# A change to a kernel

A Trainium2 kernel in raw Bass. Each change is traced through the code before it is run; then its result is given, and at the end why.

## The inputs

From the reference program:

~~~python
D_MODEL = 1024
BATCH = 1
SEQ = 256
DEPTH = 1
GRID_W = 64
CTX_LEN = 256
N_MIXERS = 2
N_HEADS = 16
HEAD_DIM = D_MODEL // N_HEADS
NA_MAX_ROWS = 8
NA_COLS = 16
POOL_SIZES = (2, 4, 8, 16)
N_POOL_GROUPS = len(POOL_SIZES)
POOL_GROUP_DIM = D_MODEL // N_POOL_GROUPS
N_EXPERTS = 32
TOP_K = 4
D_EXPERT = D_MODEL
SWIGLU_LIMIT = 7.0
SWIGLU_ALPHA = 1.702
RMS_EPS = 1e-6
N_ATTN_LAYERS = (DEPTH + N_MIXERS - 1) // N_MIXERS
N_POOL_LAYERS = DEPTH // N_MIXERS
kernel_name = 'hybrid_natten_pool_moe_dit'
_drawn_inputs = setup_inputs
def setup_inputs(seed: int = 0) -> dict:
    key = jax.random.key(seed)
    ks = jax.random.split(key, 20)
    f32 = jnp.float32
    D = D_MODEL
    nrm = lambda k, shape, s: jax.random.normal(k, shape, f32) * s
    return {
        'x': nrm(ks[0], (BATCH, SEQ, D), 1.0),
        'c': nrm(ks[1], (BATCH, D), 1.0),
        'ctx': nrm(ks[2], (BATCH, CTX_LEN, D), 1.0),
        'c_ctx': nrm(ks[3], (D,), 1.0),
        'ada_w': nrm(ks[4], (DEPTH, D, 6 * D), 0.5 * D ** -0.5),
        'ada_b': nrm(ks[5], (DEPTH, 6 * D), 0.02),
        'norm_g': 1.0 + nrm(ks[6], (DEPTH, 4, D), 0.05),
        'na_w_qkv': nrm(ks[7], (N_ATTN_LAYERS, D, 3 * D), D ** -0.5),
        'na_w_o': nrm(ks[8], (N_ATTN_LAYERS, D, D), D ** -0.5),
        'na_rpb': nrm(ks[9], (N_ATTN_LAYERS, N_HEADS, 2 * NA_MAX_ROWS - 1, 2 * NA_COLS - 1), 0.1),
        'pool_w': nrm(ks[10], (N_POOL_LAYERS, N_POOL_GROUPS, POOL_GROUP_DIM, POOL_GROUP_DIM), POOL_GROUP_DIM ** -0.5),
        'pool_b': nrm(ks[11], (N_POOL_LAYERS, N_POOL_GROUPS, POOL_GROUP_DIM), 0.02),
        'pool_scale': 1.0 + nrm(ks[12], (N_POOL_LAYERS, D), 0.1),
        'moe_w_router': nrm(ks[13], (DEPTH, D, N_EXPERTS), D ** -0.5),
        'moe_b_router': nrm(ks[14], (DEPTH, N_EXPERTS), 0.01),
        'moe_w_up': nrm(ks[15], (DEPTH, N_EXPERTS, D, 2 * D_EXPERT), D ** -0.5),
        'moe_b_up': nrm(ks[16], (DEPTH, N_EXPERTS, 2 * D_EXPERT), 0.02),
        'moe_w_down': nrm(ks[17], (DEPTH, N_EXPERTS, D_EXPERT, D), D_EXPERT ** -0.5),
        'moe_b_down': nrm(ks[18], (DEPTH, N_EXPERTS, D), 0.02),
    }
def setup_inputs(seed=0):
    import zlib
    import numpy as np
    out = dict(_drawn_inputs(seed))
    spreads = {}
    factors = {'na_rpb': 4.332, 'moe_b_up': 8.0, 'moe_b_down': 8.0, 'moe_b_router': 2.778}
    for name, (base, spread) in spreads.items():
        noise = np.random.default_rng([zlib.crc32(name.encode()), seed]).standard_normal(out[name].shape)
        drawn = base * np.exp(spread * noise) if base else spread * noise
        out[name] = __import__('jax').numpy.asarray(drawn.astype(out[name].dtype))
    for name, factor in factors.items():
        out[name] = (out[name] * factor).astype(out[name].dtype)
    return out
~~~

## The kernel

This version passes the check below. Parts that the changes do not touch are left out, as marked.

~~~python
from contextlib import ExitStack
import concourse.bass as bass
import numpy as np
from concourse import mybir
from concourse.alu_op_type import AluOpType as ALU
F32 = mybir.dt.float32
F32R = mybir.dt.float32r
BF16 = mybir.dt.bfloat16
I32 = mybir.dt.int32
ACT = mybir.ActivationFunctionType
AX = mybir.AxisListType
P = 128
D = 1024
TOK = 256
CTX = 256
KC = D // P
HEADS, HD = 16, 64
GRID_W, ROWS, WIN = 64, 4, 16
# ... lines 19 to 26 stand in the diff
FIXED = len(PLACE_OF) - 1
NCOL = FIXED + 1 + MAX_EXTRA + 1
EPS = 1e-6
NEG = -1.0e30
NOT_A_LOGIT = -3.0e38
LIMIT, ALPHA = 7.0, 1.702
HALF = 512
RING = 12
ADA0, QK, VV, ADA1, ADA2, WO, EXP = 0, 8, 16, 20, 28, 36, 40
PER, UPS = 6, 4
BUFS = 8
BIAS_SLOTS, BIAS_ROWS = 10, 6
def build(nc, x, c, ctx_in, c_ctx, ada_w, ada_b, norm_g, w_qkv, w_o, rpb, w_router, b_router,
          w_up, b_up, w_down, b_down, out):
    with ExitStack() as st:
        def sb(name, shape, dt=F32):
            return st.enter_context(nc.sbuf_tensor(name, shape, dt))
# ... lines 44 to 49 left out
        bank = [pair[i // 2][:, i % 2, :] for i in range(8)]
# ... lines 51 to 68 left out
        h2 = q_mem[:, :].rearrange("p (t d) -> p t d", t=2)
# ... lines 70 to 72 left out
        xT = v_mem[:, 0:512].rearrange("p (j s) -> p j s", j=4)
# ... lines 74 to 77 left out
        aT = v_mem[:, 2560:3072].rearrange("p (j s) -> p j s", j=4)
        y_high, y_low = v_round[:, 3072:3584], hT_low_mem[:, 512:1024]
        combT = v_round[:, 3584:3840].rearrange("p (t s) -> p t s", t=2)
# ... lines 81 to 88 left out
        mod_high, mod = [], []
# ... lines 90 to 106 left out
        pick = pT_mem[:, 384:512].rearrange("p (t s) -> p t s", t=2)
        gT = pT_mem[0:E, 768:768 + TOK]
        comb = pT_mem[:, 512:768].rearrange("p (t a s) -> p t a s", t=2, a=2)
        w_high = [pT_high[:, :], gain_high[:, :]]
        ident = sb("ident", [P, P])
        ones = sb("ones", [P, P])
        before = sb("before", [P, P])
# ... lines 114 to 133 left out
        br = sb("br", [P, E])
        bup = q_mem[0:E, :]
        xe = hT_mem[:, 0:HALF]
        bup_parts = adab[:, 0:2, :].rearrange("p g n -> p (g n)").bitcast(BF16)[0:3 * E, :]
# ... lines 138 to 146 stand in the diff
        bsel = mod[1][0:3 * E, 640:640 + SLOTS // 2].bitcast(BF16)
        gate_slot = sb("gate_slot", [P, 1])
        rank_col = sb("rank_col", [P, 2, NCOL])
        gate_col = sb("gate_col", [P, 2, NCOL])
        block_no = sb("block_no", [E, NCOL])
        whose_i = sb("whose_i", [1, NCOL], I32)
        total_i = sb("total_i", [1, 1], I32)
        turn = sb("turn", [E, NCOL])
        turn_rank = sb("turn_rank", [E, NCOL])
        middle, last_one, number = sb("middle", [E, 1]), sb("last_one", [E, 1]), sb("number", [E, 1])
        slot_in = [sem(f"slot_in{i}") for i in range(RING)]
        expert_in = [sem(f"expert_in{j}") for j in range(PER)]
# ... lines 159 to 165 left out
        in_bdown, in_bup, out_done = sem("in_bdown"), sem("in_bup"), sem("out_done")
# ... lines 167 to 189 left out
        counts_done, blocks_ready, first_done = sem("counts_done"), sem("blocks_ready"), sem("first_done")
# ... lines 191 to 197 left out
        aT_low, aT_high, aT_dve, aT_act = sem("aT_low"), sem("aT_high"), sem("aT_dve"), sem("aT_act")
        y_ready, y_split, slot_gates = sem("y_ready"), sem("y_split"), sem("slot_gates")
        lin_done, y_done = sem("lin_done"), sem("y_done")
        heavy_ready, heavy_counted, over_ready = sem("heavy_ready"), sem("heavy_counted"), sem("over_ready")
        part_done, acc_done = sem("part_done"), sem("acc_done")
        gated, fin_ready = sem("gated"), sem("fin_ready")
        def chunk_here(eng, n):
            eng.wait_ge(slot_in[n % RING], 16 * (n // RING + 1))
        def expert_chunk_here(eng, p, j):
# ... lines 207 to 212 stand in the diff
                return kT_mem[:, :]
            if i == 1:
                return tokens[:, :, :].rearrange("p a d -> p (a d)")
            return ring[:, 2 * i - 4:2 * i - 2, :].rearrange("p s n -> p (s n)")
# ... lines 217 to 236 left out
        def load_bias(eng, h):
            s = h % BIAS_SLOTS
            for half in range(2):
                first = (h * RPB_ROWS + 5 - half) * RPB_COLS + 15 - (GRID_W - 1)
                src = bass.AP(rpb.tensor, first, [[1, GRID_W], [RPB_COLS, BIAS_ROWS], [1, GRID_W]])
                dst = bias[64 * half:64 * half + 64, s, :]
                eng.dma_start(dst.rearrange("p (i c) -> p i c", i=BIAS_ROWS), src).then_inc(in_bias[s], 16)
# ... lines 244 to 255 left out
        def _(sp):
# ... lines 257 to 272 left out
            def load(n):
                if n >= RING:
                    sp.wait_ge(ring_free, n - RING + 1)
                src = source(n)
                dst = wchunk(n)
                if len(src.shape) == 3:
                    dst = dst.rearrange("p (k n) -> p k n", k=2)
                sp.dma_start(dst, src).then_inc(slot_in[n % RING], 16)
            sp.dma_start(tokens[:, 0:2, :], token_rows(x)).then_inc(in_x, 16)
            for n in range(4):
                load(n)
            sp.dma_start(tokens[:, 2:4, :], token_rows(ctx_in)).then_inc(in_ctx, 16)
            for n in range(4, ADA1):
                load(n)
            sp.wait_ge(tr_done, 8)
            for h in range(BIAS_SLOTS):
                load_bias(sp, h)
            for n in range(ADA1, WO):
                load(n)
            for h in range(BIAS_SLOTS, HEADS):
                sp.wait_ge(bias_used, 2 * ((h - BIAS_SLOTS) // 2 + 1))
                load_bias(sp, h)
# ... lines 295 to 304 stand in the diff
                    sp.wait_ge(expert_in[j], 16 * p)
                    load_chunk(e, j, p)
            for j in range(2, PER):
                sp.wait_ge(ring_free, ADA2 + 2 * (j - 2) + 2)
                load_chunk(0, j, 0)
            sp.wait_ge(s_done, DUOS)
            load_chunk(0, 0, 0)
            sp.wait_ge(bias_used, DUOS)
            load_chunk(0, 1, 0)
            for j in range(2):
                sp.wait_ge(ring_free, WO + 2 * j + 2)
                sp.wait_ge(expert_in[j], 16)
                load_chunk(SECOND, j, 1)
            load_expert(SECOND, 1, range(2, PER))
            sp.wait_ge(tables_ready, 1)
# ... lines 320 to 322 left out
            last_block = number_of_blocks(sp)
            with sp.Fori(FIXED, last_block) as b:
                e = sp.value_load(whose_i[0:1, bass.ds(b, 1)], min_val=0, max_val=E - 1)
                for j in range(PER):
                    sp.wait_ge(ring_free, b * PER + (EXP + PER * (FIXED_PLACES - FIXED - 1) + j + 1))
                    load_chunk(e, j, FIXED_PLACES)
            for t in range(2):
                for i in range(2):
                    h = slice(HALF * i, HALF * i + HALF)
                    sp.wait_ge(fin_ready, 2 * t + (i + 1))
                    sp.dma_start(out[0][P * t:P * t + P, h], tmp[:, t, h]).then_inc(out_done, 16)
            sp.wait_ge(out_done, 64)
        @block.gpsimd
        def _(pool):
            g = nc.gpsimd
            n = 0
            g.memset(ones[:, :], 1.0).then_inc(pool_step, 1)
            g.memset(ident[:, :], 0.0).then_inc(pool_step, 1)
            g.memset(neghalf[:, :], -0.5).then_inc(consts, 1)
            g.iota(slot_no[:, :, :], [[0, 2], [1, SLOTS]], base=1, channel_multiplier=0,
                   allow_small_or_imprecise_dtypes=True).then_inc(consts, 1)
            pool.wait_ge(pool_step, 2)
            for j in range(4):
                pool.wait_ge(consts, 2 + j)
# ... lines 347 to 352 left out
            g.affine_select(out=ident[:, :], in_=ident[:, :], compare_op=ALU.not_equal, fill=1.0, base=0,
# ... lines 354 to 374 left out
            g.tensor_scalar(qcol[:, :], qcol[:, :], -float(WIN // 2), 0.0, ALU.add, ALU.max).then_inc(pool_step, 1)
            pool.wait_ge(pool_step, 6)
            g.tensor_scalar(qcol[:, :], qcol[:, :], float(GRID_W - WIN), 0.0, ALU.min, ALU.add).then_inc(pool_step, 1)
            pool.wait_ge(pool_step, 7)
            g.tensor_scalar(wmask[:, :], wmask[:, :], qcol[:, 0:1], None, ALU.subtract).then_inc(pool_step, 1)
            pool.wait_ge(pool_step, 8)
            g.tensor_scalar(wtmp[:, 0, :], wmask[:, :], 0.0, NEG, ALU.is_lt, ALU.mult).then_inc(pool_step, 1)
            g.tensor_scalar(wtmp[:, 1, :], wmask[:, :], float(WIN - 1), NEG, ALU.is_gt, ALU.mult).then_inc(pool_step, 1)
            pool.wait_ge(pool_step, 10)
            g.tensor_tensor(wmask[:, :], wtmp[:, 0, :], wtmp[:, 1, :], ALU.add).then_inc(pool_step, 1)
            pool.wait_ge(pool_step, 11)
            for j in range(4):
                pool.wait_ge(ctx_high, j + 1)
                g.tensor_tensor(hT_low[:, 2 * j:2 * j + 2, TOK:2 * TOK], hT[:, 2 * j:2 * j + 2, TOK:2 * TOK],
                                h_high[j][:, :, TOK:2 * TOK], ALU.subtract).then_inc(ctx_split, 1)
            def gain_row(i):
# ... lines 391 to 394 left out
                pool.dma_start(gain[:, :], norm_g[0][i:i + 1, :].to_broadcast([P, D])).then_inc(in_gain, 16)
            def mask_bias(h):
# ... lines 397 to 399 left out
                g.tensor_tensor(rows8, rows8, wmask[:, :].unsqueeze(1).to_broadcast([P, BIAS_ROWS, GRID_W]),
                                ALU.add).then_inc(bias_ready, 1)
# ... lines 402 to 404 left out
            for m in range(DUOS):
                pool.wait_ge(sum_inv, m + 1)
                for j in range(2):
                    pr = probs[2 * (m % 2) + j]
                    g.tensor_scalar(pr, pr, rinv[:, m % 2, j:j + 1], 1.0, ALU.mult, ALU.mult).then_inc(prob_ready, 1)
# ... lines 410 to 419 left out
        def _(sc):
# ... lines 421 to 507 left out
            sc.dma_start(bdown, b_down[0]).then_inc(in_bdown, 16)
# ... lines 509 to 533 left out
            def take_xT(b):
                sc.wait_ge(xeT_done, b + 1)
                s.activation(xT, bank[3][:, :].rearrange("p (j s) -> p j s", j=4), ACT.Copy).then_inc(xT_ready, 1)
            take_xe(0)
            sc.wait_ge(gT_done, 1)
            s.activation(gT, bank[7][0:E, 0:TOK], ACT.Copy).then_inc(gT_ready, 1)
            take_xT(0)
            sc.wait_ge(rT_done, 1)
            s.activation(rT, bank[7][0:E, 0:TOK], ACT.Copy).then_inc(rT_ready, 1)
            def block_step(b, is_first=False):
                sc.wait_ge(combT_done, b + 1)
                if not is_first:
                    sc.wait_ge(combT_ready, b)
                    sc.wait_ge(y_split, b)
                s.activation(comb_gates, bank[4][:, 0:TOK], ACT.Copy, accum_out=gate_slot[:, :]).then_inc(slot_gates, 1)
                sc.wait_ge(glu_ready, b + 1)
                s.activation(sig, glu, ACT.Sigmoid, scale=ALPHA).then_inc(sig_ready, 1)
                take_xe(b + 1)
                sc.wait_ge(aT_high, b + 1)
                s.activation(aT[:, 2:4, :], bank[4][:, 0:TOK].rearrange("p (j s) -> p j s", j=2),
                             ACT.Copy).then_inc(aT_act, 1)
                take_xT(b + 1)
                sc.wait_ge(y_done, b + 1)
                sc.wait_ge(slot_gates, b + 1)
                if not is_first:
                    sc.wait_ge(part_done, b * 4 + 4)
                s.activation(y_high, bank[2][:, :], ACT.Copy, scale=gate_slot[:, 0:1]).then_inc(y_ready, 1)
            block_step(0, is_first=True)
            last_block = number_of_blocks(sc)
            with sc.Fori(1, last_block) as b:
                block_step(b)
            for t in range(2):
                sc.wait_ge(acc_done, last_block * 4 + (2 * t + 2))
# ... lines 567 to 570 left out
        def _(ve):
            d = nc.vector
            steps = [0]
            def step(ins):
                ins.then_inc(dve_step, 1)
                steps[0] += 1
                ve.wait_ge(dve_step, steps[0])
# ... lines 578 to 580 left out
            d.tensor_tensor(csig, csig, crow, ALU.mult).then_inc(c_silu, 1)
            ve.wait_ge(pool_step, 2)
            ve.wait_ge(consts, 9)
            d.tensor_scalar(sel[:, 0, :], ones[:, :], 1.0, pmod[:, 0:1], ALU.subtract, ALU.is_equal)
            step(d.tensor_scalar(sel[:, 1, :], ones[:, :], pmod[:, 0:1], None, ALU.is_equal))
# ... lines 586 to 594 stand in the diff
                    if PLACE_OF[b] in TWICE:
                        end = b + 2
                        d.memset(turn[:, b:end], float(turns[PLACE_OF[b]]))
                    else:
                        while end <= FIXED and turns[PLACE_OF[end]] - end == turns[PLACE_OF[b]] - b:
                            end += 1
                        d.tensor_scalar(turn[:, b:end], block_no[:, b:end], float(turns[PLACE_OF[b]] - b), None, ALU.add)
                    b = end
                d.tensor_scalar(number[:, :], pmod[0:E, :], 1.0, None, ALU.add)
                d.tensor_scalar(last_one[:, :], pmod[0:E, :], float(SECOND), None, ALU.is_equal)
                step(d.tensor_scalar(middle[:, :], pmod[0:E, :], float(SECOND), None, ALU.is_lt))
# ... lines 606 to 610 left out
            def mean_squares(k, src, cols):
                d.tensor_scalar(ms[:, k, 0:cols], src, 1.0 / D, EPS, ALU.mult, ALU.add).then_inc(ms_ready, 1)
            for part in range(2):
                ve.wait_ge(ssq_ready, 2 * part + 2)
                mean_squares(part, ssq[:, 2 * part:2 * part + 2], 2)
                ve.wait_ge(rstd_ready, part + 1)
                for t in range(2 * part, 2 * part + 2):
                    d.tensor_scalar(tokens[:, t, :], tokens[:, t, :], rstd[:, part, t % 2:t % 2 + 1], None,
                                    ALU.mult).then_inc(mod_ready, 1)
            def take_rows(g):
# ... lines 621 to 626 left out
                rows = adab[:, g, :]
                d.tensor_tensor(rows, bank[b][:, :], rows, ALU.add).then_inc(rows_ready, 1)
# ... lines 629 to 631 left out
            cols = bank[1][:, :].rearrange("p (m j s) -> p m j s", m=4, j=4)
            gains = gcol[:, 0:KC].rearrange("p (j m) -> p m j", m=4)
            for part in range(2):
                d.scalar_tensor_tensor(scol[:, :, :, part], cols[:, :, 2:4, part], 1.0, gains, ALU.add, ALU.mult).then_inc(cols_ready, 1)
                d.tensor_copy(hcol[:, :, :, part], cols[:, :, 0:2, part]).then_inc(cols_ready, 1)
            ve.wait_ge(cols_ready, 4)
            ve.wait_ge(tr_act, 8)
            def modulate_even(part, chunks=range(0, KC, 2)):
                for k in chunks:
                    h = hT[:, k, TOK * part:TOK * part + TOK]
                    d.tensor_scalar(h, h, scol[:, k % 4, k // 4, part:part + 1], hcol[:, k % 4, k // 4, part:part + 1],
                                    ALU.mult, ALU.add).then_inc(mod_dve, 1)
            def split_x(j):
# ... lines 645 to 648 left out
                d.tensor_tensor(hT_low[:, 2 * j:2 * j + 2, 0:TOK], h, h_high[j][:, :, 0:TOK], ALU.subtract).then_inc(x_split, 1)
            def high_ctx(j):
                ve.wait_ge(mod_dve, 4 + j + 1)
                ve.wait_ge(mod_act, 4 + j + 1)
                d.tensor_copy(h_high[j][:, :, TOK:2 * TOK], hT[:, 2 * j:2 * j + 2, TOK:2 * TOK]).then_inc(ctx_high, 1)
            def split_weights(s):
# ... lines 655 to 660 left out
                slot, cols = step_columns(s)
                w = ring[:, slot, cols]
                step(d.tensor_copy(w_high[s % 2], w))
                d.tensor_tensor(ring_low[:, slot, cols], w, w_high[s % 2], ALU.subtract).then_inc(w_split, 1)
            def take_projections(what):
                for i in range(8 * what + 1, 8 * what + 8, 2):
                    proj_here(ve, i)
                    if what == 0:
                        d.tensor_scalar(by_row(qT[:, i, :]), backwards(bank[i % 8][:, 0:TOK]), HD ** -0.5, None, ALU.mult).then_inc(proj_dve, 1)
# ... lines 670 to 744 left out
            for i in range(2):
                ve.wait_ge(bc_done, 4 + i + 1)
                h = slice(HALF * i, HALF * i + HALF)
                d.scalar_tensor_tensor(scale2[:, h], bank[i][:, :], 1.0, gain[:, h], ALU.add, ALU.mult).then_inc(bc_dve, 1)
# ... lines 749 to 755 left out
            d.tensor_copy(bup_parts[2 * E:3 * E, :], bup).then_inc(bup_split, 1)
            ve.wait_ge(in_gain, 48)
            for i in range(2):
                ve.wait_ge(bc_done, 6 + i + 1)
                h = slice(HALF * i, HALF * i + HALF)
                d.tensor_tensor(gate2[:, h], bank[2 + i][:, :], gain[:, h], ALU.mult).then_inc(bc_dve, 1)
            logit, top, rest, gate_e, mask = (small[:, 2 * i:2 * i + 2, :] for i in (0, 1, 3, 4, 5))
            def choose(t):
# ... lines 764 to 768 left out
                d.tensor_scalar(nmax[:, 0, t:t + 1], top[:, t, 0:1], -1.0, None, ALU.mult).then_inc(exp_gate_in, 1)
# ... lines 770 to 774 left out
            for t in range(2):
                for i in range(2):
                    ve.wait_ge(ssq_ready, 5 + 3 * t + i)
                    h = slice(HALF * i, HALF * i + HALF)
                    d.tensor_tensor(tmp[:, t, h], bank[4 + 2 * t + i][:, :], gate1[:, h], ALU.mult).then_inc(mx_used, 1)
# ... lines 780 to 782 left out
                if t == 1:
                    ve.wait_ge(logit0_done, 1)
                    d.tensor_tensor(logit0, bank[3][:, 0:E], br[:, :], ALU.add).then_inc(logit0_ready, 1)
                ve.wait_ge(rstd_ready, 3 + 2 * t)
                d.scalar_tensor_tensor(x1[:, t, :], tmp[:, t, :], rstd[:, 2 + 2 * t, 0:1], x1[:, t, :],
                                       ALU.mult, ALU.add).then_inc(x1_ready, 1)
# ... lines 789 to 795 left out
                d.scalar_tensor_tensor(h2[:, t, :], h2[:, t, :], rstd[:, 3 + 2 * t, 0:1], shift2[:, :],
                                       ALU.mult, ALU.add).then_inc(h2_ready, 1)
            choose(1)
            ve.wait_ge(rank_done, 1)
            d.scalar_tensor_tensor(rank_e, bank[0][:, 0:2 * E].rearrange("p (t e) -> p t e", t=2), 1.0, mask, ALU.add,
                                   ALU.mult).then_inc(rank_ready, 1)
            ve.wait_ge(rank_ready, 1)
            def make_pick(ranks, b):
                for t in range(2):
                    ins = d.tensor_scalar(pick[:, t, :], slot_no[:, 0, :], ranks[:, t, bass.ds(b, 1)], None, ALU.is_equal)
                ins.then_inc(pick_ready, 1)
            def make_comb(ranks, gates, b):
                for t in range(2):
                    ins = d.tensor_scalar(comb[:, t, :, :], slot_no[:, :, :], ranks[:, t, bass.ds(b, 1)],
                                          gates[:, t, bass.ds(b, 1)], ALU.is_equal, ALU.mult)
                ins.then_inc(comb_ready, 1)
            def make_bsel(b):
                d.tensor_copy(bsel, owner3[:, bass.ds(b, 1)].to_broadcast([3 * E, SLOTS])).then_inc(bsel_ready, 1)
            make_pick(rank_e, 0)
            for t in range(2):
                ve.wait_ge(mask_ready, t + 1)
                ve.wait_ge(exp_gate, t + 1)
                step(d.tensor_tensor(gate_e[:, t, :], gate_e[:, t, :], mask[:, t, :], ALU.mult))
                step(d.tensor_reduce(top[:, t, 10:11], gate_e[:, t, :], AX.X, ALU.add))
                step(d.reciprocal(top[:, t, 11:12], top[:, t, 10:11]))
# ... lines 821 to 853 stand in the diff
            step(d.scalar_tensor_tensor(base_over, place, done, owner_over, ALU.add, ALU.mult))
            d.tensor_tensor(owner, owner_fixed, owner_over, ALU.add)
            step(d.scalar_tensor_tensor(base, base_over, -float(SLOTS), base_fixed, ALU.mult, ALU.add))
            d.tensor_copy(owner3[0:E, :], owner).then_inc(owner_ready, 1)
            for i in range(1, 3):
                ins = d.tensor_copy(owner3[E * i:E * i + E, :], owner)
            step(ins)
            ve.wait_ge(tables_done, 1)
            d.tensor_copy(whose_i[:, :], bank[6][0:1, 64:64 + NCOL])
            d.tensor_scalar(total_i[:, :], bank[6][0:1, 128:129], float(FIXED + 1), None, ALU.add)
            d.tensor_copy(rank_col[:, :, :], bank[5][:, 0:2 * NCOL].rearrange("p (t b) -> p t b", t=2))
            ins = d.tensor_copy(gate_col[:, :, :], bank[5][:, 2 * NCOL:4 * NCOL].rearrange("p (t b) -> p t b", t=2))
            ins.then_inc(tables_ready, 1)
            ve.wait_ge(tables_ready, 1)
            def add_part(t, b, is_first=False, banks=(6, 7)):
                ve.wait_ge(part_done, b * 4 + (2 * t + 2))
# ... lines 870 to 885 stand in the diff
                d.tensor_scalar(glu, bank[0][:, :], LIMIT, None, ALU.min).then_inc(glu_ready, 1)
                ve.wait_ge(glu_ready, b + 1)
                ve.wait_ge(sig_ready, b + 1)
                d.tensor_tensor(glu, glu, sig, ALU.mult).then_inc(pre_ready, 1)
                ve.wait_ge(lin_done, b + 1)
                d.tensor_scalar(lin, bank[1][:, :], LIMIT, -LIMIT, ALU.min, ALU.max).then_inc(lin_ready, 1)
                ve.wait_ge(pre_ready, b + 1)
                ve.wait_ge(lin_ready, b + 1)
                d.scalar_tensor_tensor(act, lin, 1.0, glu, ALU.add, ALU.mult).then_inc(act_ready, 1)
                ve.wait_ge(aT_low, b + 1)
                d.tensor_copy(aT[:, 0:2, :], bank[5][:, 0:TOK].rearrange("p (j s) -> p j s", j=2)).then_inc(aT_dve, 1)
                make_bsel(b + 1)
                make_comb(rank_col, gate_col, b + 1)
# ... lines 899 to 906 stand in the diff
                ve.wait_ge(acc_done, last_block * 4 + (2 * t + 2))
                d.tensor_tensor(tmp[:, t, :], acc[:, t, :], gate2[:, :], ALU.mult).then_inc(gated, 1)
            def last_mean(t):
                ve.wait_ge(ssq_ready, 11 + t)
                mean_squares(6 + t, ssq4[:, t:t + 1], 1)
            def finish(t):
                ve.wait_ge(gated, t + 1)
                ve.wait_ge(rstd_ready, 7 + t)
                for i in range(2):
                    h = slice(HALF * i, HALF * i + HALF)
                    d.scalar_tensor_tensor(tmp[:, t, h], tmp[:, t, h], rstd[:, 6 + t, 0:1], x1[:, t, h],
                                           ALU.mult, ALU.add).then_inc(fin_ready, 1)
# ... lines 919 to 927 left out
        def _(pe):
            mm, tr = nc.tensor.matmul, nc.tensor.transpose
# ... lines 930 to 933 left out
            tr(bank[1][:, 0:2 * KC], csig, ident[0:2 * KC, 0:2 * KC]).then_inc(c_T, 1)
# ... lines 935 to 967 left out
            for s in range(24):
# ... lines 969 to 974 left out
                slot, cols = step_columns(s)
                w_parts = ring_low[:, slot, cols], w_high[s % 2], w_high[s % 2]
                h_parts = h_high[k // 2][:, k % 2, :], h_high[k // 2][:, k % 2, :], hT_low[:, k, :]
                for i in range(8):
# ... lines 979 to 981 left out
                    for part, (w, h) in enumerate(zip(w_parts, h_parts)):
                        if what < 2:
                            cols = TOK * (what + 1)
                            out_, left, right = bank[i][:, 0:cols], w[:, P * i:P * i + P], h[:, 0:cols]
                        else:
                            t, j = i // 2, i % 2
                            out_, left, right = bank[i][:, :], h[:, P * t:P * t + P], w[:, HALF * j:HALF * j + HALF]
# ... lines 989 to 1055 left out
            tr(bank[7][:, 0:2 * KC], ada_rows[:, :], ident[0:2 * KC, 0:2 * KC]).then_inc(colsT_done, 1)
# ... lines 1057 to 1072 left out
            mm(bank[3][:, 0:E], ones[:, :], wr_sum, start=True, stop=True).then_inc(logit0_done, 1)
            for t in range(2):
# ... lines 1075 to 1087 left out
                for half in range(2):
                    pe.wait_ge(x1T_ready, 2 * t + half + 1)
                    for j in range(4):
                        k = 4 * half + j
                        last = mm(bank[4 + 2 * t][32 * j:32 * j + 32, 0:P], wr2[:, k, :], x1T[:, k, P * t:P * t + P],
                                  start=half == 0, stop=half == 1)
                last.then_inc(part_logit_done, 1)
                pe.wait_ge(part_logit_ready, t + 1)
                mm(bank[5 + 2 * t][:, 0:E], part_logit[:, t, :], ident4, start=True, stop=True).then_inc(logit_done, 1)
            mask = small[:, 10:12, :]
            pe.wait_ge(mask_ready, 1)
            mm(bank[0][:, 0:E], before[:, :], mask[:, 0, :], start=True, stop=True)
            mm(bank[0][:, E:2 * E], ones[:, :], mask[:, 0, :], start=True, stop=False)
            idle_products(bank[4], 6)
            pe.wait_ge(mask_ready, 2)
            mm(bank[0][:, E:2 * E], before[:, :], mask[:, 1, :], start=False, stop=True).then_inc(rank_done, 1)
# ... lines 1104 to 1120 stand in the diff
            gather(0)
            for t in range(2):
                last = mm(bank[6][0:E, 0:1], mask[:, t, :], ones[:, 0:1], start=t == 0, stop=t == 1)
            last.then_inc(counts_done, 1)
            pe.wait_ge(gates_ready, 2)
            for t in range(2):
                last = tr(bank[7][0:E, P * t:P * t + P], gate_e2[:, t, :], ident[:, :])
            last.then_inc(gT_done, 1)
            transpose_xe(0)
            pe.wait_ge(rank_ready, 1)
            pe.wait_ge(gT_ready, 1)
# ... lines 1132 to 1143 stand in the diff
                mm(bank[6][0:1, 64:64 + NCOL], pmod[0:E, 0:1], owner, start=True, stop=True)
                mm(bank[6][0:1, 128:129], over, ones[0:E, 0:1], start=True, stop=True)
                for t in range(2):
                    mm(bank[5][:, NCOL * t:NCOL * t + NCOL], rT[:, P * t:P * t + P], owner, start=True, stop=False)
                    mm(bank[5][:, NCOL * t:NCOL * t + NCOL], ones[0:E, :], base, start=False, stop=True)
# ... lines 1149 to 1184 stand in the diff
                def chunk_arrived(j):
                    if not is_again:
                        expert_chunk_here(pe, place_no, j)
                def up_chunk(j):
# ... lines 1189 to 1201 left out
                if is_first:
                    count_extra()
                else:
                    pe.wait_ge(y_split, b)
                    pe.wait_ge(combT_ready, b)
                    combine(0, b)
                up_chunk(1)
                if is_first:
                    make_tables()
                else:
# ... lines 1212 to 1225 stand in the diff
                up(0, KC - 1).then_inc(glu_done, 1)
                up(1, KC - 2)
                up(1, KC - 1).then_inc(lin_done, 1)
# ... lines 1229 to 1240 stand in the diff
                for k in range(KC):
                    half, j = k // 4, k % 4
# ... lines 1243 to 1251 stand in the diff
            def is_fixed(b):
                return isinstance(b, int)
            pe.wait_ge(bup_split, 1)
            for b in range(FIXED):
                p = PLACE_OF[b]
                block_step(b, p, is_first=b == 0, is_again=b > 0 and PLACE_OF[b - 1] == p, is_last=PLACE_OF[b + 1] != p)
            last_block = number_of_blocks(pe)
            with pe.Fori(FIXED, last_block) as b:
                block_step(b, FIXED_PLACES)
            pe.wait_ge(y_split, last_block)
            pe.wait_ge(combT_ready, last_block)
            combine(0, last_block, LAST_BANKS[0])
# ... lines 1264 to 1279 left out
~~~

## The check

Each version is built for the chip and then run in the instruction-level simulator with its race detector on. The run must end, and the outputs must be finite and agree with the reference within bounds. A version can fail by a data race, a semaphore race, a deadlock, NaN or inf, wrong values, a read of memory that it has not written, or a refusal by the build. The simulator fills memory that was never written with NaN and refuses most reads of bytes that still belong to an earlier tile. The race detector takes semaphore waits and drains, with what follows from them, as order. Queue order serves between TensorE's matmuls and transposes, except in the row-tile case below; on another engine it does not order a compute instruction's write after an earlier compute instruction's read, whatever the distance. It also counts as data races, when nothing orders them, two engines on one PSUM bank and 32-partition quadrant, reads included; two matmuls from different row tiles of one tiling mode into one bank and quadrant; and two Pool instructions in which different Q7 cores both read or both write the same 16 partitions, the cores being counted from each operand's start partition. A wait on an engine's compute instruction covers its earlier compute instructions. Most reads of SBUF or PSUM bytes last written under another tensor's name are refused, padding included.

## Change 1, to the kernel above

~~~diff
--- before.py
+++ after.py
@@ -19,8 +19,11 @@
 RPB_ROWS, RPB_COLS = 15, 31
 E, TOPK = 32, 4
 SLOTS = 64
-MAX_EXTRA = (TOK * TOPK) // SLOTS - 1
 TWICE = (6, 14, 22)
+HALVES = (2, 4, 9, 11, 17, 19, 26, 28)
+HALF_SLOTS = SLOTS // 2
+SMALL_SHARE = TOK * TOPK * len(HALVES) // (E - 2)
+MAX_EXTRA = SMALL_SHARE // (HALF_SLOTS + 1) + (TOK * TOPK - SMALL_SHARE) // (SLOTS + 1) + 1
 SECOND = E - 1
 FIXED_PLACES = E - 1
 PLACE_OF = [p for p in range(FIXED_PLACES) for _ in range(2 if p in TWICE else 1)] + [FIXED_PLACES]
@@ -138,9 +141,11 @@
         bup_part = hT_mem[0:E, 2048:3072].bitcast(BF16)
         bdown = extra[0:E, 2048:3072]
         rank_e, gate_e2 = small[:, 6:8, :], small[:, 4:6, :]
-        rT, blocks, first = mod[1][0:E, 0:TOK], mod[1][0:E, 256:260], mod[1][0:E, 260:261]
-        heavy, my_turn, twice, over, done = (mod[1][0:E, a:a + 1] for a in range(264, 269))
-        light_turn, heavy_lead, chosen_turn, upto, extra_blocks = (mod[1][0:E, a:a + 1] for a in range(272, 277))
+        rT, count, first = mod[1][0:E, 0:TOK], mod[1][0:E, 259:260], mod[1][0:E, 260:261]
+        classes = mod[1][0:E, 264:266]
+        heavy, small_one, my_turn, twice, over, done = (mod[1][0:E, a:a + 1] for a in range(264, 270))
+        middle_turn, heavy_lead, chosen_turn, upto, left, small_lead, at_half = (mod[1][0:E, a:a + 1] for a in range(272, 279))
+        more = mod[1][0:E, 280:283]
         owner_fixed, owner_over, base_over, base_fixed = (mod[1][0:E, a:a + NCOL] for a in (704, 768, 832, 896))
         owner, base, place, inside = (mod[1][0:E, a:a + NCOL] for a in (320, 384, 448, 512))
         owner3 = mod[1][0:3 * E, 576:576 + NCOL]
@@ -207,6 +212,9 @@
             eng.wait_ge(expert_in[j], p * 16 + 16)
         def slot_of(n):
             return (n + 8) % RING
+        def tiles(b):
+            rows = HALF_SLOTS if isinstance(b, int) and b < FIXED and PLACE_OF[b] in HALVES else SLOTS
+            return P // rows, rows, D * rows // P
         def expert_chunk(p, j):
             i = (PER * p + j) % BUFS
             if i == 0:
@@ -295,10 +303,15 @@
             for n in range(WO, EXP):
                 load(n)
             up_2k = w_up[0].rearrange("e (j p k) n -> e j p (k n)", p=P, k=2)
-            down_4k = w_down[0].rearrange("e (j p k) n -> e j p (k n)", p=P, k=4)
+            down_4k = w_down[0].rearrange("e (j u p k) n -> e j p u (k n)", u=2, p=P, k=2)
             def load_chunk(e, j, p):
-                src = (up_2k[bass.ds(e, 1), j] if j < UPS else down_4k[bass.ds(e, 1), j - UPS])
-                sp.dma_start(expert_chunk(p, j), src.rearrange("a p n -> (a p) n")).then_inc(expert_in[j], 16)
+                dst = expert_chunk(p, j)
+                if j < UPS:
+                    src = up_2k[bass.ds(e, 1), j].rearrange("a p n -> (a p) n")
+                else:
+                    src = down_4k[bass.ds(e, 1), j - UPS].rearrange("a p u n -> (a p) u n")
+                    dst = dst.rearrange("p (u n) -> p u n", u=2)
+                sp.dma_start(dst, src).then_inc(expert_in[j], 16)
             def load_expert(e, p, chunks=range(PER)):
                 for j in chunks:
                     sp.wait_ge(ring_free, EXP + PER * p + j - BUFS + 1)
@@ -586,9 +599,8 @@
             def make_turns():
                 d.memset(turn[:, FIXED + 1:NCOL], -1.0)
                 d.memset(turn_rank[:, :], 0.0)
-                lights = [p for p in range(2, E) if p not in TWICE]
-                turns = {0: 0, 1: 1} | {p: 2 + i for i, p in enumerate(TWICE)} | {
-                    p: 2 + len(TWICE) + i for i, p in enumerate(lights)}
+                middles = [p for p in range(2, E) if p not in TWICE and p not in HALVES]
+                turns = {0: 0, 1: 1} | {p: 2 + i for i, p in enumerate(list(TWICE) + middles + list(HALVES))}
                 b = 0
                 while b <= FIXED:
                     end = b + 1
@@ -821,33 +833,40 @@
                 d.tensor_scalar(gate_e2[:, t, :], gate_e[:, t, :], top[:, t, 11:12], None, ALU.mult).then_inc(gates_ready, 1)
             ve.wait_ge(gates_ready, 2)
             ve.wait_ge(counts_done, 1)
-            step(d.tensor_copy(blocks[:, 3:4], bank[6][0:E, 0:1]))
-            d.tensor_scalar(heavy, blocks[:, 3:4], float(SLOTS), middle[:, 0:1], ALU.is_gt, ALU.mult).then_inc(heavy_ready, 1)
-            step(d.tensor_scalar(blocks[:, 0:1], blocks[:, 3:4], float(SLOTS), 1.0, ALU.is_gt, ALU.add))
-            step(d.tensor_scalar(blocks[:, 1:2], blocks[:, 3:4], float(2 * SLOTS), blocks[:, 0:1], ALU.is_gt, ALU.add))
-            step(d.tensor_scalar(blocks[:, 2:3], blocks[:, 3:4], float(3 * SLOTS), blocks[:, 1:2], ALU.is_gt, ALU.add))
+            step(d.tensor_copy(count, bank[6][0:E, 0:1]))
+            d.tensor_scalar(small_one, count, float(HALF_SLOTS), middle[:, 0:1], ALU.is_le, ALU.mult).then_inc(heavy_ready, 1)
+            d.tensor_scalar(heavy, count, float(SLOTS), middle[:, 0:1], ALU.is_gt, ALU.mult).then_inc(heavy_ready, 1)
             make_comb(rank_e, gate_e2, 0)
             for i in range(3):
                 ins = d.tensor_scalar(owner3[E * i:E * i + E, 0:1], pmod[E * i:E * i + E, 0:1], 0.0, None, ALU.is_equal)
             step(ins)
             make_bsel(0)
             ve.wait_ge(heavy_counted, 1)
-            heavies_before, heavies = bank[6][0:E, 8:9], bank[6][0:E, 9:10]
-            step(d.tensor_scalar(light_turn, heavies, number[:, 0:1], None, ALU.add))
-            step(d.tensor_tensor(light_turn, light_turn, heavies_before, ALU.subtract))
-            step(d.scalar_tensor_tensor(heavy_lead, heavies_before, 2.0, light_turn, ALU.add, ALU.subtract))
-            step(d.scalar_tensor_tensor(chosen_turn, heavy_lead, heavy, light_turn, ALU.mult, ALU.add))
+            heavies_before, smalls_before, heavies, smalls = (bank[6][0:E, a:a + 1] for a in range(8, 12))
+            step(d.tensor_scalar(middle_turn, heavies, number[:, 0:1], None, ALU.add))
+            step(d.tensor_tensor(middle_turn, middle_turn, heavies_before, ALU.subtract))
+            step(d.tensor_tensor(middle_turn, middle_turn, smalls_before, ALU.subtract))
+            step(d.tensor_copy(small_lead, smalls_before))
+            step(d.tensor_tensor(small_lead, small_lead, smalls, ALU.subtract))
+            d.scalar_tensor_tensor(small_lead, small_lead, float(E), middle_turn, ALU.add, ALU.subtract)
+            step(d.scalar_tensor_tensor(heavy_lead, heavies_before, 2.0, middle_turn, ALU.add, ALU.subtract))
+            step(d.scalar_tensor_tensor(chosen_turn, heavy_lead, heavy, middle_turn, ALU.mult, ALU.add))
+            step(d.scalar_tensor_tensor(chosen_turn, small_lead, small_one, chosen_turn, ALU.mult, ALU.add))
             step(d.tensor_scalar(my_turn, chosen_turn, middle[:, 0:1], last_one[:, 0:1], ALU.mult, ALU.add))
+            d.tensor_scalar(at_half, my_turn, float(E - len(HALVES)), -0.5, ALU.is_ge, ALU.mult)
             step(d.tensor_scalar(upto, my_turn, float(1 + len(TWICE)), None, ALU.is_le))
             step(d.scalar_tensor_tensor(twice, my_turn, 2.0, upto, ALU.is_ge, ALU.mult))
-            step(d.scalar_tensor_tensor(extra_blocks, blocks[:, 2:3], -1.0, twice, ALU.add, ALU.subtract))
-            d.tensor_scalar(over, extra_blocks, 0.0, None, ALU.max).then_inc(over_ready, 1)
-            d.tensor_scalar(done, twice, 1.0, None, ALU.add)
+            step(d.scalar_tensor_tensor(done, twice, 1.0, at_half, ALU.add, ALU.add))
+            step(d.scalar_tensor_tensor(left, done, -float(SLOTS), count, ALU.mult, ALU.add))
+            step(d.tensor_scalar(more[:, 0:1], left, 0.0, None, ALU.is_gt))
+            step(d.scalar_tensor_tensor(more[:, 1:2], left, float(SLOTS), more[:, 0:1], ALU.is_gt, ALU.add))
+            step(d.scalar_tensor_tensor(more[:, 2:3], left, float(2 * SLOTS), more[:, 1:2], ALU.is_gt, ALU.add))
+            d.scalar_tensor_tensor(over, left, float(3 * SLOTS), more[:, 2:3], ALU.is_gt, ALU.add).then_inc(over_ready, 1)
             step(d.tensor_scalar(owner_fixed, turn[:, :], my_turn, None, ALU.is_equal))
             step(d.tensor_tensor(base_fixed, owner_fixed, turn_rank[:, :], ALU.mult))
             ve.wait_ge(first_done, 1)
             ve.wait_ge(over_ready, 1)
-            step(d.tensor_copy(first, bank[6][0:E, 10:11]))
+            step(d.tensor_copy(first, bank[6][0:E, 12:13]))
             step(d.tensor_scalar(place, block_no[:, :], -float(FIXED + 1), first, ALU.add, ALU.subtract))
             step(d.tensor_scalar(inside, place, over, None, ALU.is_lt))
             step(d.scalar_tensor_tensor(owner_over, place, 0.0, inside, ALU.is_ge, ALU.mult))
@@ -870,16 +889,17 @@
                 for n in range(2):
                     dst = acc[:, t, HALF * n:HALF * n + HALF]
                     if is_first:
-                        d.tensor_copy(dst, bank[banks[n]][:, :]).then_inc(acc_done, 1)
+                        d.tensor_copy(dst, bank[banks[n]][:, :]).then_inc(acc_done, 1 + (4 if (t, n) == (0, 0) else 0))
                     else:
                         d.tensor_tensor(dst, dst, bank[banks[n]][:, :], ALU.add).then_inc(acc_done, 1)
-            def block_step(b, is_first=False):
+            def block_step(b, is_first=False, is_second=False):
                 ve.wait_ge(gather_done, b + 1)
                 make_pick(rank_col, b + 1)
+                if not (is_first or is_second):
+                    ve.wait_ge(acc_done, b * 4)
                 if not is_first:
-                    ve.wait_ge(acc_done, b * 4)
-                add_part(0, b, is_first)
-                add_part(1, b, is_first)
+                    add_part(0, b, is_second)
+                    add_part(1, b, is_second)
                 ve.wait_ge(slot_gates, b + 1)
                 d.tensor_scalar(combT, comb_gates.rearrange("p (t s) -> p t s", t=2), 0.0, None, ALU.is_gt).then_inc(combT_ready, 1)
                 ve.wait_ge(glu_done, b + 1)
@@ -899,8 +919,9 @@
                 ve.wait_ge(y_ready, b + 1)
                 d.scalar_tensor_tensor(y_low, bank[2][:, :], gate_slot[:, 0:1], y_high, ALU.mult, ALU.subtract).then_inc(y_split, 1)
             block_step(0, is_first=True)
+            block_step(1, is_second=True)
             last_block = number_of_blocks(ve)
-            with ve.Fori(1, last_block) as b:
+            with ve.Fori(2, last_block) as b:
                 block_step(b)
             ve.wait_ge(acc_done, last_block * 4)
             def gate_rows(t):
@@ -1104,17 +1125,18 @@
             idle_products(bank[4], 3)
             pe.wait_ge(h2_ready, 2)
             def gather(b, frees=False):
+                parts, rows, cols = tiles(b)
                 pe.wait_ge(pick_ready, b + 1)
                 for t in range(2):
-                    for n in range(2):
-                        last = mm(bank[3][64 * n:64 * n + 64, :], pick[:, t, :], h2[:, t, HALF * n:HALF * n + HALF],
+                    for n in range(parts):
+                        last = mm(bank[3][rows * n:rows * n + rows, 0:cols], pick[:, t, 0:rows], h2[:, t, cols * n:cols * n + cols],
                                   start=t == 0, stop=t == 1)
                         if (t, n) == (0, 0) and frees:
                             last.then_inc(ring_free, 1)
                 last.then_inc(gather_done, 1)
             def transpose_xe(b):
                 pe.wait_ge(xe_ready, b + 1)
-                for j in range(4):
+                for j in range(KC // tiles(b)[0]):
                     c0 = 2 * P * (j // 2) + j % 2
                     last = tr(bank[3][:, P * j:P * j + P], xe[:, c0:c0 + 2 * P - 1:2], ident[:, :])
                 last.then_inc(xeT_done, 1)
@@ -1132,12 +1154,12 @@
             for t in range(2):
                 last = tr(bank[7][0:E, P * t:P * t + P], rank_e[:, t, :], ident[:, :])
             last.then_inc(rT_done, 1)
-            pe.wait_ge(heavy_ready, 1)
-            mm(bank[6][0:E, 8:9], before[0:E, 0:E], heavy, start=True, stop=True)
-            mm(bank[6][0:E, 9:10], ones[0:E, 0:E], heavy, start=True, stop=True).then_inc(heavy_counted, 1)
+            pe.wait_ge(heavy_ready, 2)
+            mm(bank[6][0:E, 8:10], before[0:E, 0:E], classes, start=True, stop=True)
+            mm(bank[6][0:E, 10:12], ones[0:E, 0:E], classes, start=True, stop=True).then_inc(heavy_counted, 1)
             def count_extra():
                 pe.wait_ge(over_ready, 1)
-                mm(bank[6][0:E, 10:11], before[0:E, 0:E], over, start=True, stop=True).then_inc(first_done, 1)
+                mm(bank[6][0:E, 12:13], before[0:E, 0:E], over, start=True, stop=True).then_inc(first_done, 1)
             def make_tables():
                 pe.wait_ge(owner_ready, 1)
                 pe.wait_ge(rT_ready, 1)
@@ -1149,36 +1171,42 @@
                 for t in range(2):
                     last = mm(bank[5][:, NCOL * (2 + t):NCOL * (3 + t)], gT[:, P * t:P * t + P], owner, start=True, stop=True)
                 last.then_inc(tables_done, 1)
-            def start_sums(t):
-                pe.wait_ge(in_bdown, 16)
-                if t == 0:
+            def combine(t, b, banks=(6, 7)):
+                parts, rows, cols = tiles(b - 1)
+                per_bank = parts // 2
+                is_start = isinstance(b, int) and b == 1
+                if banks == (6, 7) and not (is_start and t == 0):
+                    pe.wait_ge(acc_done, b * 4 + 2 * t)
+                if is_start:
+                    pe.wait_ge(in_bdown, 16)
                     pe.wait_ge(tables_ready, 1)
-                else:
-                    pe.wait_ge(acc_done, 2)
-                for n in range(2):
-                    mm(bank[6 + n][:, :], gT[:, P * t:P * t + P], bdown[:, HALF * n:HALF * n + HALF],
-                       start=True, stop=True).then_inc(part_done, 1)
-            def combine(t, b, banks=(6, 7)):
-                if banks == (6, 7):
-                    pe.wait_ge(acc_done, b * 4 + 2 * t)
-                for n in range(2):
-                    mm(bank[banks[n]][:, :], combT[64 * n:64 * n + 64, t, :], y_high[64 * n:64 * n + 64, :],
-                       start=True, stop=False)
-                for n in range(2):
-                    mm(bank[banks[n]][:, :], combT[64 * n:64 * n + 64, t, :], y_low[64 * n:64 * n + 64, :],
-                       start=False, stop=True).then_inc(part_done, 1)
+                    for n in range(2):
+                        mm(bank[banks[n]][:, :], gT[:, P * t:P * t + P], bdown[:, HALF * n:HALF * n + HALF],
+                           start=True, stop=False)
+                for turn_no in range(per_bank):
+                    for part in (y_high, y_low):
+                        for n in range(turn_no, parts, per_bank):
+                            c0 = cols * turn_no
+                            last = mm(bank[banks[n // per_bank]][:, c0:c0 + cols], combT[rows * n:rows * n + rows, t, :],
+                                      part[rows * n:rows * n + rows, 0:cols],
+                                      start=part is y_high and not is_start, stop=part is y_low)
+                            if part is y_low and turn_no == per_bank - 1:
+                                last.then_inc(part_done, 1 + (4 if is_start and (t, n) == (0, 0) else 0))
             def block_step(b, p, is_first=False, is_again=False, is_last=True):
+                parts, rows, cols = tiles(b)
                 def up(half, k):
                     w = expert_chunk(p, k // 2)[:, 2 * D * (k % 2):2 * D * (k % 2) + 2 * D]
-                    for n in range(2):
-                        c0 = D * half + HALF * n
-                        last = mm(bank[half][64 * n:64 * n + 64, :], xT[:, k % 4, 64 * (k // 4):64 * (k // 4) + 64],
-                                  w[:, c0:c0 + HALF], start=is_first and k == 0, stop=k == KC - 1)
+                    per = KC // parts
+                    r0 = rows * (k // per)
+                    for n in range(parts):
+                        c0 = D * half + cols * n
+                        last = mm(bank[half][rows * n:rows * n + rows, 0:cols], xT[:, k % per, r0:r0 + rows],
+                                  w[:, c0:c0 + cols], start=is_first and k == 0, stop=k == KC - 1)
                     return last
                 def add_bias(half):
-                    for n in range(2):
-                        c0 = D * half + HALF * n
-                        ins = mm(bank[half][64 * n:64 * n + 64, :], bsel, bup_parts[:, c0:c0 + HALF],
+                    for n in range(parts):
+                        c0 = D * half + cols * n
+                        ins = mm(bank[half][rows * n:rows * n + rows, 0:cols], bsel[:, 0:rows], bup_parts[:, c0:c0 + cols],
                                  start=not is_first, stop=False)
                         if (half, n) == (0, 0) and not (is_first or is_again):
                             ins.then_inc(ring_free, 1)
@@ -1212,14 +1240,17 @@
                     combine(1, b)
                 up_chunk(2)
                 if is_first:
-                    start_sums(0)
-                    start_sums(1)
                     pe.wait_ge(bsel_ready, 1)
                     add_bias(0)
                     add_bias(1)
                 pe.wait_ge(comb_ready, b + 1)
                 for t in range(2):
-                    last = tr(bank[4][:, P * t:P * t + P], comb[:, t, :, :].rearrange("p a s -> p (a s)"), ident[:, :])
+                    if parts == 2:
+                        last = tr(bank[4][:, P * t:P * t + P], comb[:, t, :, :].rearrange("p a s -> p (a s)"), ident[:, :])
+                        continue
+                    for n in range(parts):
+                        last = mm(bank[4][rows * n:rows * n + rows, P * t:P * t + P], comb[:, t, 0, 0:rows], ident[:, :],
+                                  start=True, stop=True)
                 last.then_inc(combT_done, 1)
                 chunk_arrived(UPS - 1)
                 up(0, KC - 2)
@@ -1229,12 +1260,15 @@
                 gather(b + 1, frees=is_last)
                 pe.wait_ge(act_ready, b + 1)
                 for j in range(2):
-                    last = tr(bank[5][:, P * j:P * j + P], act[:, j:HALF:4], ident[:, :])
+                    last = tr(bank[5][:, P * j:P * j + P], act[:, j:2 * P:2], ident[:, :])
+                    if j == 0 and parts > 2:
+                        last.then_inc(aT_high, 1)
                 last.then_inc(aT_low, 1)
-                pe.wait_ge(slot_gates, b + 1)
-                for j in range(2):
-                    last = tr(bank[4][:, P * j:P * j + P], act[:, 2 + j:HALF:4], ident[:, :])
-                last.then_inc(aT_high, 1)
+                if parts == 2:
+                    pe.wait_ge(slot_gates, b + 1)
+                    for j in range(2):
+                        last = tr(bank[4][:, P * j:P * j + P], act[:, 2 * P + j:HALF:2], ident[:, :])
+                    last.then_inc(aT_high, 1)
                 transpose_xe(b + 1)
                 pe.wait_ge(aT_dve, b + 1)
                 pe.wait_ge(aT_act, b + 1)
@@ -1243,9 +1277,11 @@
                     if j == 0:
                         chunk_arrived(UPS + half)
                     w = expert_chunk(p, UPS + half)[:, D * j:D * j + D]
-                    for n in range(2):
-                        last = mm(bank[2][64 * n:64 * n + 64, :], aT[:, j, 64 * half:64 * half + 64],
-                                  w[:, HALF * n:HALF * n + HALF], start=k == 0, stop=k == KC - 1)
+                    per = KC // parts
+                    r0 = rows * (k // per)
+                    for n in range(parts):
+                        last = mm(bank[2][rows * n:rows * n + rows, 0:cols], aT[:, k % per, r0:r0 + rows],
+                                  w[:, cols * n:cols * n + cols], start=k == 0, stop=k == KC - 1)
                     if k == 3 and is_last:
                         last.then_inc(ring_free, 1)
                 last.then_inc(y_done, 1)
~~~

### Trace

1. The hunks, in order.
- Constants: `HALVES`, `HALF_SLOTS` = 32, `SMALL_SHARE`, new `MAX_EXTRA`; `NCOL` changes.
- New names in `mod[1]`, columns 259 to 283.
- `tiles(b)`: (2, 64, 512), or (4, 32, 256) for a half block.
- `load_chunk`: new row order for `w_down`.
- `make_turns`: `HALVES` places take the last turns.
- VectorE routing: three classes, `heavy_ready` to 2, `bank[6]` columns 8 to 12.
- `add_part` and VectorE `block_step`: block 0 adds nothing, one `acc_done` increment is 5.
- `gather`, `transpose_xe`: shapes from `tiles`; `bank[3]`.
- Class counts on TensorE.
- `start_sums` folded into `combine`; row tiles into banks 6 and 7; `part_done`.
- `up`, `add_bias`, `bank[4]` through `mm` for four parts.
- `act` transposes, `aT_high` moved, the `slot_gates` wait put under `parts == 2`; down matmuls.

2. Sizes. `SMALL_SHARE` = 1024·8 // 30 = 273. `MAX_EXTRA` = 273 // 33 + 751 // 65 + 1 = 8 + 11 + 1 = 20. `PLACE_OF` has 31 + 3 + 1 = 35 entries, so `FIXED` = 34 and `NCOL` = 56. The tables in `mod[1]` are 64 apart; `bank[6]` columns 64 to 119 stay below 128; 4·56 = 224 fits `bank[5]`. All fit.

3. Block numbers. `PLACE_OF` begins 0,1,2,3,4,5,6,6,7. Block 2 is the first half block, between full blocks 1 and 3. Turns: `TWICE` 2 to 4, 19 middles (30 − 3 − 8) 5 to 23, `HALVES` 24 to 31; `at_half` tests `my_turn >= 24`, which agrees. A small expert gets `smalls_before − smalls + 32`, the last turns. `classes` (264:266) is `heavy` then `small_one`, matching columns 8 to 11. `done` = 0.5 gives a base of −32 for the first extra block.

4. Neighbours on VectorE. `small_lead` and `at_half` are written without `step`, and each is followed by a stepped instruction before its reader; a wait covers earlier instructions. `bank[6]` column 12 is written after `over_ready`, later than the reads of columns 8 to 11, and `first` is read after `first_done`. Ordered.

5. `part_done` and `acc_done`. Can the jump of 5 be missed? In `combine(0, 1)`, `per_bank` = 1, `turn_no` = 0, and n = 0 adds 5, n = 1 adds 1: 6 = 1·4 + 2, which `add_part(0, 1)` waits for. `combine(1, 1)` gives 8, the value ScalarE waits for at b = 1. `acc_done` runs 5, 6, 7, 8; `combine(1, 1)` waits 6, `combine(0, 2)` waits 8. For `combine(t, 3)`, `turn_no` = 1 gives n = 1, 3, two increments per t. The counts hold.

6. Weight rows. Full block: `act[:, j:256:2]` puts, for half h, feature 512h + 2p + j on partition p; chunk `UPS + half`, columns `D*j` with j = 2u + k, holds row 512·half + 256u + 2p + k. They match. Half block: part n holds features 256n to 256n + 255; k gives `r0` = 32·(k // 2), feature 256·(k // 2) + 2p + k % 2; k = 6 is half 1, u = 1, row 768 + 2p. The layouts agree, and `up_2k` gives the same form.

7. Row tiles in `combine(0, 3)`. Turn 0 issues n = 0 (rows 0 to 31) into bank 6 and n = 2 into bank 7, columns 0:256, all four quadrants. Turn 1 issues n = 1 (rows 32 to 63) into bank 6, columns 256:512. Two row tiles of the 32-row mode write one bank and quadrant. Is there a wait between the turns? The loop holds none, and turn 0 increments nothing (`turn_no == per_bank - 1` fails). The check excepts row tiles from queue order; the Trainium skill, "PSUM — Partial Sum Buffer", states that different row tiles may not be in one bank at once and that software must synchronise them. This is a data race on every schedule, in block 3. The `start=True` of turn 1 clears bits only after turn 0's group is issued in full, so the values themselves would survive.

8. `bank[4]` in block 2. `aT_high` now fires on the first `bank[5]` transpose. ScalarE waits `aT_high` ≥ 3 and then reads `bank[4][:, 0:TOK]` into `aT[:, 2:4, :]`; the bank holds the comb product, written, finite and unused by `k % per` ∈ {0, 1}. Its next writer is block 3's `tr(bank[4]...)`, after `pe.wait_ge(aT_act, b + 1)`. The `comb_gates` read precedes that copy on ScalarE, so `aT_act` covers it and the dropped `slot_gates` wait leaves no gap here. VectorE reads `bank[5]` only after `aT_low`.

9. `bank[3]` for the half block. `gather(2)` writes columns 0:256 over all 128 partitions; `transpose_xe(2)` runs j = 0, 1 and writes columns 0:256. `take_xT` copies all 512 columns; the upper half holds block 1's transposes under the same name, finite. The body of `take_xe` is left out. Banks 0, 1 and 2 are likewise read whole by VectorE and ScalarE; the stale columns come from block 1, `glu` stale values stay finite, and `y_high` columns 256:512 are not read by `part[..., 0:cols]`.

10. `combine(0, 1)` with the bias. The `gT` × `bdown` matmul has K = 32, rows 0 to 31, `start=True` into banks 6 and 7; then K = 64 matmuls follow, rows 0 to 63 into bank 6 and rows 64 to 127 into bank 7, with `start=False`. Bank 7 thus gets a 32-row tile at row 0 and then a 64-row tile at row 64 with no wait. The check counts row tiles "of one tiling mode"; these are a 32-row and a 64-row mode, so the counted case is not plainly met, though a report here remains possible and would also be a data race. `tables_ready` orders VectorE's reads of `bank[6]` before the write. `combine(0, 2)` waits `acc_done` 8 and uses one row tile per bank.

11. Legality. Outputs at partitions 0, 32, 64, 96 with 32 columns already appear in the logit matmuls. `combT[96:128]` with `y_high[96:128]` start together at 96, a position the Trainium skill, "TensorE: Matmul & The Clock Gate", lists as valid. `mm(bank[4]..., comb[:, t, 0, 0:rows], ident)` takes its weights from the view of `pT_mem` and `ident` in fp32; the dtype of `pT_mem` is left out, and the existing transposes pair the same two. Widths are at most 512. Half blocks lie below 34, so `tiles` is static; VectorE's loop from 2 needs no shape.

12. Weighing. Counts, layouts and routing close in steps 2 to 6, and banks 3 and 4 close in steps 8 and 9. The certain fault is step 7: matmuls from row tiles 0 and 32 into bank 6, and 64 and 96 into bank 7, with no semaphore between, reached in block 3 on any input. Step 10 is possible, earlier, and of the same kind. The version is expected to build and then fail with a PSUM data race.

Verdict before the run: it fails with a data race (chance of passing: 10 in 100).

### Result

The version failed with a data race.

~~~text
PsumBankConflict: PSUM bank conflict (core 0): PE WRITE(pair3) and the earlier PE WRITE(pair3) both use PSUM bank 6, partitions 0-31, and nothing orders them: the earlier instruction is PE instruction #1422 and engine PE is only synchronized with PE instructions through #1407. PSUM collision: two Tensor Engine matmuls from different row tiles (stationary operands at SBUF partitions 0 and 32, tiling mode 32x128) write the same PSUM bank quadrant (partitions 0-127 and 0-127) without ordering. The PE array runs different row tiles of one tiling mode concurrently; on trn2 this is NRT error 1004 (PSUM_COLLISION) at 4 or more fp32 columns per matmul and silently wrong sums at 1-2 columns.
Prior Instruction I-4648 :  PE Matmult out=[dt.float32@pair3_set:[[1024, 128], [1, 256]]] in=[dt.float32r@hT_low_set+512:[[4096, 32], [1, 256]], dt.float32r@v_round_set+3584:[[4096, 32], [1, 128]]] start_tensor_calc=False stop_tensor_calc=True tile_size=(32, 128) tile_position=(0, 0) 
Current Instruction I-4650 :  PE Matmult out=[dt.float32@pair3_set+256:[[1024, 128], [1, 256]]] in=[dt.float32r@v_round_set+134144:[[4096, 32], [1, 256]], dt.float32r@v_round_set+134656:[[4096, 32], [1, 128]]] start_tensor_calc=True stop_tensor_calc=False tile_size=(32, 128) tile_position=(32, 0) 
~~~

## Trying a fix

Step 7 found this. Instructions I-4648 (`y_low`, rows 0 to 31) and I-4650 (`y_high`, row tile 32) share bank 6, and PE is synchronized only through #1407, before #1422. A repair can count turn 0 on `part_done` and wait for it before turn 1.

~~~diff
--- before.py
+++ after.py
@@ -1185,4 +1185,6 @@
                            start=True, stop=False)
                 for turn_no in range(per_bank):
+                    if turn_no > 0:
+                        pe.wait_ge(part_done, b * 4 + 2 * t + turn_no)
                     for part in (y_high, y_low):
                         for n in range(turn_no, parts, per_bank):
@@ -1191,5 +1193,5 @@
                                       part[rows * n:rows * n + rows, 0:cols],
                                       start=part is y_high and not is_start, stop=part is y_low)
-                            if part is y_low and turn_no == per_bank - 1:
+                            if part is y_low and (per_bank == 1 or n >= per_bank):
                                 last.then_inc(part_done, 1 + (4 if is_start and (t, n) == (0, 0) else 0))
             def block_step(b, p, is_first=False, is_again=False, is_last=True):
~~~

In a half block n = 2 closes turn 0 with one increment and n = 3 closes turn 1 with the other. The wait for 4b + 2t + 1 covers the earlier bank 6 and bank 7 matmuls, and VectorE and ScalarE still wait for the last one at unchanged totals. Full blocks keep their counts. The remaining risk is a later fault that the abort hid, likely in left-out lines or in the routing values; the trace closed most of these. Chance of passing: 82 in 100.

The patched version passed the check.

The run confirms that one wait per half-block `combine` call closes the fault and that the shared `part_done` totals still serve VectorE and ScalarE; the patched version was not run on a chip. It cures the fault: the wait also orders row tiles 64 and 96 in bank 7, the same slip. It gives up the overlap of turn 0 with turn 1; the half blocks stay whole. The increment moved to `n >= per_bank` was not tested alone.

## Why change 1 failed

Queue order does not separate two row tiles of one tiling mode that write one PSUM bank and quadrant, even at disjoint columns; the rule is in the Trainium skill, "PSUM — Partial Sum Buffer". The earlier `combine` was safe because each bank took one 64-row tile there. A chip would be harmed: the page gives error 1004 at 4 or more fp32 columns, and these matmuls have 256 (not run).

The trace in hindsight. Step 7 decided it. Its "the values themselves would survive" is unsupported: it argues from issue order, while these row tiles run concurrently and collide; values were not run.

Step 10's `gT` × `bdown` matmul before the 64-row tiles stays in the patched version, so the check accepts it; the chip is not run. The `bank[4]` lines of step 8 stay as well and passed.

Step 9 rested on the left-out `take_xe`, step 11 on the left-out dtype of `pT_mem`.

To carry over. When a change splits a matmul's contraction rows into several row tiles, list the operand start partition, the bank and the output quadrants of each matmul. Two row tiles of one tiling mode in one bank and quadrant need a semaphore wait or a drain between them, or outputs in separate banks or quadrants; disjoint columns are not enough.
